# A change to a kernel

A Trainium2 kernel in raw Bass. Each change is traced through the code before it is run; then its result is given, and at the end why.

## The inputs

From the reference program:

~~~python
D_MODEL = 1024
BATCH = 1
SEQ = 256
DEPTH = 2
CHUNK = 64
Q_BLOCK = 128
ROPE_THETA = 500000.0
HEAD_DIM = 64
MLA_HEADS = 8
DIFF_HEADS = 4
FOX_HEADS = 4
D_MIX = (MLA_HEADS + DIFF_HEADS + FOX_HEADS) * HEAD_DIM
MLA_Q_RANK = 384
MLA_KV_RANK = 256
MLA_NOPE = 64
MLA_ROPE = 32
MLA_V = HEAD_DIM
DIFF_QK = HEAD_DIM // 2
DIFF_V = HEAD_DIM
DIFF_ROT = DIFF_QK // 4
DIFF_W = DIFF_HEADS * HEAD_DIM
FOX_W = FOX_HEADS * HEAD_DIM
IN_SPLITS = (MLA_Q_RANK, MLA_KV_RANK, MLA_ROPE,
             DIFF_W, DIFF_W, DIFF_W,
             FOX_W, FOX_W, FOX_W, FOX_HEADS)
IN_COLS = MLA_Q_RANK + MLA_KV_RANK + MLA_ROPE + 3 * DIFF_W + 3 * FOX_W + FOX_HEADS
N_EXPERTS = 16
N_GROUPS = 4
GROUP_SIZE = N_EXPERTS // N_GROUPS
TOP_K = 2
D_EXPERT = 512
DEEPNORM_ALPHA = (2 * DEPTH) ** 0.25
DEEPNORM_BETA = (8 * DEPTH) ** -0.25
LN_EPS = 1e-5
RMS_EPS = 1e-6
NEG_INF = -1e30
F32 = jnp.float32
D_FF = 2816
FFN_RESIDUAL = 0.5
SSD_HEADS = 16
SSD_HEAD_DIM = 64
SSD_GROUPS = 2
WINDOW = 128
def setup_inputs(seed=0):
    out = dict(first_inputs(seed))
    for name, value in second_inputs(seed + 1).items():
        if name != "x":
            out[name + "_2"] = value
    return out
def setup_inputs(seed=0):
    import zlib
    import numpy as np
    out = dict(_drawn_inputs(seed))
    spreads = {}
    factors = {'mla_q_norm_g': 8.0,
     'mla_kv_norm_g': 3.213,
     'diff_lam_k1': 3.323,
     'diff_subln_g': 2.715,
     'mem_norm_2': 7.332,
     'mem_knorm_2': 8.0,
     'ssd_conv_b_2': 3.858,
     'attn_bqkv_2': 4.569,
     'attn_qnorm_2': 7.84,
     'attn_knorm_2': 8.0,
     'attn_sinks_2': 18.825,
     'attn_bo_2': 4.142,
     'xattn_norm_2': 8.0,
     'xattn_qnorm_2': 8.0}
    for name, (base, spread) in spreads.items():
        noise = np.random.default_rng([zlib.crc32(name.encode()), seed]).standard_normal(out[name].shape)
        drawn = base * np.exp(spread * noise) if base else spread * noise
        out[name] = jnp.asarray(drawn.astype(out[name].dtype))
    for name, factor in factors.items():
        out[name] = (out[name] * factor).astype(out[name].dtype)
    return out
~~~

## The kernel

This version passes the check below. Parts that the changes do not touch are left out, as marked.

~~~python
from collections import Counter, namedtuple
from contextlib import ExitStack
import math
import numpy as np
import concourse.bass as bass
from concourse import mybir
F32 = mybir.dt.float32
F32R = mybir.dt.float32r
I32 = mybir.dt.int32
ACT = mybir.ActivationFunctionType
ALU = mybir.AluOpType
AXX = mybir.AxisListType.X
D, T, DEPTH, HD = 1024, 256, 2, 64
F, NE, FE = 2816, 16, 512
# ... lines 15 to 18 left out
NEG = -1e30
# ... lines 20 to 23 left out
IN_AT = {n: sum(IN_PARTS[m] for m in IN_ORDER[:i]) for i, n in enumerate(IN_ORDER)}
def constants():
# ... lines 26 to 28 left out
    out["zto"] = np.concatenate([np.zeros((128, 128)), (p[:, None] <= p[None, :]) * 1.0, np.ones((128, 128))], axis=1)
    k = np.arange(256)
    q1 = 128 + p
    out["mchunk"] = np.where(k[None, :] // 64 <= q1[:, None] // 64, 0.0, NEG)
    out["mframe"] = np.where(k[None, :] <= q1[:, None], 0.0, NEG)
    out["mseg"] = np.where(p[:, None] <= p[None, :], 0.0, NEG)
    fm = [500000.0 ** (-i / 32) for i in range(0, 32, 2)]
    fd = [500000.0 ** (-i / 8) for i in range(0, 8, 2)]
    out["invf"] = np.tile(np.array(fm + fd), (128, 1))
    out["iota"] = np.tile(np.arange(128), (128, 1))
    out["c4"] = np.tile(np.arange(4, 0, -1), (128, 1))
# ... lines 40 to 66 left out
        at, i = 64 * (h % 2) + 32 * (h // 2 % 2), h // 4
# ... lines 68 to 78 left out
    at, out = 0, {}
# ... lines 80 to 101 left out
    at = 0
# ... lines 103 to 108 left out
    return sum(c for _, c in ROWS[stage])
# ... lines 110 to 118 left out
def pack_moving(W, wide=512):
    K, N = W.shape
# ... lines 121 to 125 left out
    return np.stack([g, u], axis=1).reshape(-1)
# ... lines 127 to 166 left out
        at, cols = 0, {}
# ... lines 168 to 246 left out
    def tick(self, *keys, sem=None, by=1):
        sem = sem or self.name
        self.n[sem] += by
        for key in keys:
            self.K.at[key] = Mark(sem, self.n[sem])
        return self.K.sem[sem], by
# ... lines 253 to 255 left out
    def need(self, *keys):
        out = []
        for key in keys:
            if key is None or self.dry:
                continue
            if isinstance(key, list):
                out += self.need(*key)
                continue
            sem, value = key if isinstance(key, Mark) else self.K.at[key]
            if value > self.seen.get(sem, 0):
                self.seen[sem] = value
                out.append((self.K.sem[sem], value))
        return out
# ... lines 269 to 281 left out
        after = Counter(c.n)
# ... lines 283 to 309 left out
def woven(steps, width):
    going, left = [], list(steps)
    while going or left:
        if len(going) < width and left:
            going.append(left.pop(0))
        for gen in list(going):
            try:
                next(gen)
            except StopIteration:
                going.remove(gen)
        yield
def interleave(steps, width):
    run(woven(steps, width))
def run(steps):
    for _ in steps:
        pass
def mixed(main, side, places):
    at = 0
    for place in places:
        while at < place:
            next(main)
            at += 1
# ... lines 332 to 337 stand in the diff
        if x is None:
            places.append(len(steps))
        else:
            steps.append(x)
    return steps, places
def bc(ap, axis, n):
    ap = ap.unsqueeze(axis)
    shape = list(ap.shape)
    shape[axis] = n
    return ap.broadcast_to(shape)
def r3(ap, b):
    return ap.rearrange("p (a b) -> p a b", b=b)
# ... lines 350 to 352 left out
class Kernel:
# ... lines 354 to 365 left out
        self.gb_ = sb("gb_", 2 * D)
# ... lines 367 to 371 left out
        self.st = sb("st", 288)
# ... lines 373 to 376 left out
        self.bank = [ctx.enter_context(nc.psum_tensor(f"bank{i}", [128, 512], F32)) for i in range(8)]
# ... lines 378 to 380 left out
        self.at = {}
        self.ident = self.c("ident")
        self.zto = self.c("zto")
        self.tri, self.ones = self.zto[:, 128:256], self.zto[:, 256:384]
# ... lines 385 to 399 left out
    def c(self, name):
        a, n = CONST[name]
        return self.const[:, a:a + n]
# ... lines 403 to 410 left out
    def room(self, at, n, count=None):
# ... lines 412 to 417 left out
        name, at, n = self.chunks[i]
# ... lines 419 to 436 left out
    def split_dve(self, v, c):
        i = c.splits
        c.splits += 1
        if i >= len(self.chunks):
            return
        n = self.chunks[i][2]
        for p, (x, y) in enumerate(((0, n // 2), (n // 2, n))):
            for w in c.need(("ld", i, p), ("hi", i, p), ("used", i - NR) if i >= NR else None):
                v.wait_ge(*w)
            v.tensor_tensor(self.lo[i % NR][:, x:y], self.stage[(2 * i + p) % (2 * NS)][:, :y - x],
                            self.hi[i % NR][:, x:y].bitcast(F32), ALU.subtract).then_inc(
                *c.tick(("lo", i, p), sem="lo"))
    def pieces(self, c, name, Kd, N, wide=512):
        kt = Kd // 128
        turn = 0
        for n0, w, k0, n in plan_moving(Kd, N, wide):
            c.chunk(name)
            yield turn, n0, w, k0 + n == kt
            turn += k0 + n == kt
    def moving_pe(self, t, c, S, name, Kd, N, ready, free, src=None, turned=False, pairs=PAIRS, wide=512, quarters=False):
# ... lines 457 to 505 left out
    def pair_pe(self, t, c, S, name, f, bank, ready, free, turned=False):
# ... lines 507 to 543 left out
    def turn_pe(self, t, c, S, tag, src, kts, ready, free, b0=4, strip=None):
# ... lines 545 to 555 left out
    def turn_act(self, a, c, S, tag, kts, scale=None, free=None, hi=None, b0=4):
        hi = self.thi if hi is None else hi
        for n, k0 in enumerate(range(0, kts, 2)):
# ... lines 559 to 565 left out
            else:
                for j in range(kk):
                    a.activation(hi[:, (k0 + j) * T:(k0 + j + 1) * T], bank[:, j * T:(j + 1) * T], ACT.Copy,
                                 scale=self.vec(scale, k0 + j)).then_inc(*c.tick((S, tag, "hi", n)))
    def turn_dve(self, v, c, S, tag, kts, scale=None, free=None, hi=None, lo=None, b0=4):
# ... lines 571 to 588 left out
    def turned(S, tag, kts=8):
# ... lines 590 to 597 left out
        st = self.ln_st(tt)
# ... lines 599 to 604 left out
    def ln_pow(self, g, c, S, joined=False):
        for tt in range(2):
# ... lines 607 to 611 left out
        for tt in range(2):
# ... lines 613 to 625 left out
        for tt in range(2):
# ... lines 627 to 639 left out
    def rms_dve(self, v, c, S, tag, groups, width, eps, col):
        ss = self.st[:, col:col + groups]
        for w in c.need((S, tag, "ss")):
            v.wait_ge(*w)
        v.tensor_scalar(ss, ss, 1.0 / width, eps, ALU.mult, ALU.add).then_inc(*c.tick((S, tag, "ms")))
    def rms_pool(self, g, c, S, tag, groups, col):
        for w in c.need((S, tag, "ms")):
            g.wait_ge(*w)
        g.tensor_tensor(self.st[:, col + groups:col + 2 * groups], self.st[:, col:col + groups],
                        self.c("half")[:, :1].broadcast_to([128, groups]), ALU.pow).then_inc(*c.tick((S, tag, "r")))
    def rms_x_act(self, a, c, S, src, ready, junk):
        for tt in range(2):
            self.rms_act(a, c, S, ("n", tt), src[tt], 1, D, ready[tt], 64 + 8 * tt, junk)
    def rms_x_dve(self, v, c, S, src, out):
        for tt in range(2):
# ... lines 655 to 660 left out
        for tt in range(2):
# ... lines 662 to 677 left out
    def heads_act(self, a, c, S, tag, n, width, dst, banks, p0=0, free=None):
# ... lines 679 to 686 left out
    def heads_dve(self, v, c, S, tag, n, width, dst, banks, p0=0, free=None):
# ... lines 688 to 705 left out
        interleave([one(u) for u in range(n)], 2)
        return order
    def attention_pe(self, t, c, S, units, ready, free, sc, pt, lean=False, order=None):
# ... lines 709 to 752 left out
    def attention_dve(self, v, c, S, units, pt, st2=None, lean=False, order=None):
        for u, p in order or self.parts(len(units)):
            unit = units[u]
            H, nk = len(unit["heads"]), unit["nk"]
            per, nt, dv, scale = 512 // nk, nk // 128, unit["dv"], unit["scale"]
# ... lines 758 to 779 left out
                    v.tensor_scalar(b, m, -1.0, None, ALU.mult).then_inc(*c.tick((S, "bias", u)))
                else:
                    v.tensor_scalar(b, m, -scale, None, ALU.mult).then_inc(*c.tick((S, "bias", u)))
# ... lines 783 to 821 left out
    def attention_act(self, a, c, S, units, sc, pt, order=None):
# ... lines 823 to 842 left out
    def gated_pe(self, t, c, S, name, plan, ready, turned, free4, free0, aside=None, quad=False):
# ... lines 844 to 875 left out
    def gated_act(self, a, c, S, name, plan, at, gate=False, aside=None, quad=False):
# ... lines 877 to 894 left out
    def gated_pool(self, g, c, S, plan, at, gate, aside=None):
# ... lines 896 to 903 left out
    def gated_dve(self, v, c, S, name, plan, at, gate=False, aside=None, quad=False):
# ... lines 905 to 922 left out
    def add_dve(self, v, c, S, name, pair_turn, bias=None, split=True):
        turn, n0, w, full = pair_turn
        if split:
            self.split_dve(v, c)
        if not full:
            return
        for tt in range(2):
            x = self.x(tt)[:, n0:n0 + w]
            for y in c.need((S, name, "mm", turn, tt), c.last):
                v.wait_ge(*y)
            v.tensor_tensor(x, x, self.bank[PAIRS[turn % 2][tt]][:, :w], ALU.add).then_inc(
                *c.tick((S, name, "ev", turn, tt), (S, "x", tt), (S, "y", tt, turn)))
            if bias is not None:
                for y in c.need(c.last):
                    v.wait_ge(*y)
                v.tensor_tensor(x, x, bias[:, n0:n0 + w], ALU.add).then_inc(*c.tick((S, "x", tt)))
    def add_act(self, a, c, name):
        for _ in self.pieces(c, name, D, D):
# ... lines 941 to 945 left out
        for tt in range(2):
# ... lines 947 to 964 left out
        for tt in range(2):
# ... lines 966 to 974 left out
        for tt in range(2):
# ... lines 976 to 996 left out
        for tt in range(2):
            self.half_means_dve(v, c, S, tt)
    def begin_act(self, a, c):
        for _ in range(NR - 1):
# ... lines 1001 to 1003 left out
        xs = self.mixer_rooms()["y"]
        for tt in range(2):
# ... lines 1006 to 1020 left out
        at = q_at + 4096
        proj = self.room(0, IN_COLS, 2)
        R = {"proj": proj, "q": self.room(q_at, 768, 2), "kf": self.room(q_at + 1536, 768, 2),
             "v": self.room(q_at + 3072, 512, 2), "att": self.room(at, 1024, 4),
             "qT": self.room(at + 4096, 8 * T), "kT": self.room(at + 6144, 8 * T),
             "fqT": self.room(at + 8192, 4 * T), "fkT": self.room(at + 9216, 4 * T), "y": self.room(at + 8192, D, 2)}
# ... lines 1027 to 1037 left out
        R = self.mixer_rooms()
# ... lines 1039 to 1060 left out
        for tt, hs in ((0, range(8)), (1, range(4)), (1, range(4, 8))):
# ... lines 1062 to 1064 left out
        for tt in (0, 1):
# ... lines 1066 to 1068 left out
        for tt, hs in ((0, range(8)), (1, range(4)), (1, range(4, 8))):
# ... lines 1070 to 1080 left out
        for tt in range(2):
            self.rms_act(a, c, S, ("dn", tt), o[tt], 4, 64, (S, "o", 2), 80 + 8 * tt, self.gb_[:, 1088:1152])
    def diff_means_dve(self, v, c, S):
        for tt in range(2):
            self.rms_dve(v, c, S, ("dn", tt), 4, 64, 1e-6, 80 + 8 * tt)
    def diff_pow(self, g, c, S):
        for tt in range(2):
# ... lines 1088 to 1090 left out
        for tt in range(2):
# ... lines 1092 to 1100 left out
        S, (before, ln, src) = f"mix{l}", self.before_mixer(l)
        R = self.mixer_rooms()
# ... lines 1103 to 1110 left out
        for i, _ in enumerate(self.moving_pe(t, c, S, wi_a, D, 1024, x, [(None, None)] * 2, turned=True)):
# ... lines 1112 to 1162 left out
        S, (before, ln, src) = f"mix{l}", self.before_mixer(l)
        R = self.mixer_rooms()
# ... lines 1165 to 1192 left out
        def squares(g, n, width, ready, at):
            for tt in range(2):
                self.rms_act(a, c, S, ("lat", tt, g), self.col(proj, tt, n), 1, width, [x(tt) for x in ready], at + 16 * tt,
                             q[0][:, 0:width])
        for i, _ in enumerate(proj_in(wi_a, 1024, 0)):
# ... lines 1198 to 1272 left out
        for _ in self.pieces(c, wo_a, 512, D):
# ... lines 1274 to 1296 left out
        for tt in range(2):
# ... lines 1298 to 1328 left out
        S, (before, ln, src) = f"mix{l}", self.before_mixer(l)
        R = self.mixer_rooms()
# ... lines 1331 to 1362 left out
        def scaled(g, n, gain, at):
            for tt in range(2):
                r = self.st[:, at + 16 * tt + 1:at + 16 * tt + 2]
                for x in c.need((S, ("lat", tt, g), "r")):
                    v.wait_ge(*x)
                v.scalar_tensor_tensor(col(tt, n), col(tt, n), r, row(gain), ALU.mult, ALU.mult).then_inc(
                    *c.tick((S, "lat", g)))
        for i, _ in enumerate(proj_in(wi_a, 1024, 0)):
# ... lines 1371 to 1496 left out
        S = f"mix{l}"
        R = self.mixer_rooms()
        for i, at in ((0, 64), (1, 72)):
# ... lines 1500 to 1508 left out
        R = {"es": self.room(0, 2048), "xT": self.room(2048, 8 * T), "mm": self.room(4096, D, 2)}
# ... lines 1510 to 1527 left out
        S, R = f"moe{l}", self.moe_rooms(l)
# ... lines 1529 to 1531 left out
        for tt in range(2):
# ... lines 1533 to 1552 left out
        S, R = f"moe{l}", self.moe_rooms(l)
# ... lines 1554 to 1558 left out
        for tt in range(2):
# ... lines 1560 to 1587 left out
        S, R = f"moe{l}", self.moe_rooms(l)
# ... lines 1589 to 1613 left out
        S, R = f"moe{l}", self.moe_rooms(l)
# ... lines 1615 to 1698 left out
        S, R = f"moe{l}", self.moe_rooms(l)
# ... lines 1700 to 1702 left out
        self.ln_pow(g, c, S, joined=True)
# ... lines 1704 to 1708 left out
        S, R = f"moe{l}", self.moe_rooms(l)
# ... lines 1710 to 1739 left out
        S, R = f"moe{l}", self.moe_rooms(l)
# ... lines 1741 to 1743 left out
        for tt in range(2):
# ... lines 1745 to 1757 left out
        S, R = f"moe{l}", self.moe_rooms(l)
# ... lines 1759 to 1766 left out
        S, R = f"moe{l}", self.moe_rooms(l)
# ... lines 1768 to 1783 left out
        for tt in range(2):
# ... lines 1785 to 1793 left out
        S, R = f"moe{l}", self.moe_rooms(l)
# ... lines 1795 to 1799 left out
        S, R = f"moe{l}", self.moe_rooms(l)
# ... lines 1801 to 1887 left out
        S, R = f"moe{l}", self.moe_rooms(l)
# ... lines 1889 to 1925 left out
        S, R = f"moe{l}", self.moe_rooms(l)
# ... lines 1927 to 1991 left out
        for tt in range(2):
# ... lines 1993 to 2008 left out
    def ffn_pe(self, t, c, S):
        gain, before = self.FFN[S]
        free = self.freed(before)
        plan = plan_gated(F // 128)
# ... lines 2013 to 2026 left out
    def ffn_act(self, a, c, S):
        gain, before = self.FFN[S]
        plan = plan_gated(F // 128)
# ... lines 2030 to 2044 left out
    def ffn_dve(self, v, c, S):
        gain, before = self.FFN[S]
        plan = plan_gated(F // 128)
# ... lines 2048 to 2063 left out
        for tt in range(2):
# ... lines 2065 to 2094 left out
        S, before, wq, wo = f"cross{l}", ("ssd", "swa")[l], f"xwq{l}", f"xwo{l}"
        q, qT, P, pt = self.cross_rooms()
        free = self.freed(before)
# ... lines 2098 to 2102 left out
        for i, _ in enumerate(self.moving_pe(t, c, S, wq, D, D, n_lo, [free[0:2], free[2:4]], turned=True)):
# ... lines 2104 to 2106 left out
        for tt in range(2):
# ... lines 2108 to 2116 left out
        for tt in range(2):
# ... lines 2118 to 2138 left out
    def cross_act(self, a, c, l):
# ... lines 2140 to 2147 left out
        def heads(n):
            for w in c.need((S, ("h", n), "tp", 0)):
                a.wait_ge(*w)
            for i in range(2):
                a.activation(qT[:, (4 * n + i) * T:(4 * n + i + 1) * T], self.bank[4 + 2 * n][:, i * T:(i + 1) * T], ACT.Copy,
                             scale=self.vec(f"xqn{l}", i)).then_inc(*c.tick((S, ("h", n), "ev", 0)))
        for i, (turn, n0, w, full) in enumerate(self.pieces(c, wq, D, D)):
            self.split_act(a, c)
            if full:
                for tt in range(2):
                    for x in c.need((S, wq, "mm", turn, tt), (S, ("n", tt), "r")):
                        a.wait_ge(*x)
                    a.activation(q[tt][:, n0:n0 + w], self.bank[PAIRS[turn % 2][tt]][:, :w], ACT.Copy,
                                 scale=self.rstd(tt)).then_inc(
# ... lines 2162 to 2329 left out
    def swa_act(self, a, c):
# ... lines 2331 to 2341 left out
        def squares(n, name):
            for tt in range(2):
                x, H, _ = self.strip(n, tt)
                for w in c.need((S, name, "ev", 0, tt), (S, "fixed")):
                    a.wait_ge(*w)
                a.activation(R["sq"][n][tt][:, 0:64 * H], x, ACT.Square).then_inc(*c.tick((S, "sq", n, tt)))
# ... lines 2348 to 2374 left out
    def swa_dve(self, v, c):
# ... lines 2376 to 2378 left out
        bias = self.row("swa", "bqkv")
        self.raw_turn_dve(v, c, S, "mix_norm1")
        def dense_in(name, n0, pair, quarters=False):
            for turn, _, w, full in self.pieces(c, name, D, 512):
# ... lines 2383 to 2385 left out
                if full:
                    for tt in range(2):
                        for x in c.need((S, name, "mm", turn, tt), (S, "rows"), (S, ("n", tt), "r")):
                            v.wait_ge(*x)
                        v.scalar_tensor_tensor(qkv[tt][:, n0:n0 + w], self.bank[pair[tt]][:, :w], self.rstd(tt),
                                               bias[:, n0:n0 + w], ALU.mult, ALU.add).then_inc(*c.tick((S, name, "ev", turn, tt)))
                yield
        def dense_out(name, pairs, bias, quarters=False):
            for turn, n0, w, full in self.pieces(c, name, 512, D):
# ... lines 2395 to 2397 left out
                for tt in range(2):
# ... lines 2399 to 2403 left out
                    if bias is not None:
                        for y in c.need(c.last):
                            v.wait_ge(*y)
                        v.tensor_tensor(x, x, bias[:, n0:n0 + w], ALU.add).then_inc(*c.tick((S, "x", tt)))
# ... lines 2408 to 2418 left out
        def scaled(n):
            for tt in range(2):
                x, H, col = self.strip(n, tt)
                for w in c.need((S, ("q", n, tt), "r")):
                    v.wait_ge(*w)
                v.tensor_tensor(r3(x, 64), r3(x, 64), bc(self.st[:, col + H:col + 2 * H], 2, 64), ALU.mult).then_inc(
                    *c.tick((S, "qn", n, tt)))
        def doubled():
# ... lines 2427 to 2429 left out
            for tt in range(2):
# ... lines 2431 to 2434 left out
                v.tensor_tensor(r3(x, 64), r3(x, 64), bc(r, 2, 64), ALU.mult).then_inc(*c.tick())
                for w in c.need(c.last):
                    v.wait_ge(*w)
                v.tensor_tensor(R["kd"][tt].rearrange("p (h s d) -> p h s d", s=2, d=64), bc(r3(x, 64), 2, 2),
                                bc(bc(R["gain"], 1, 2), 1, H), ALU.mult).then_inc(*c.tick((S, "qn", "k", tt)))
# ... lines 2440 to 2476 left out
    def ssd_rooms(self):
        R = {"xr": self.room(0, D, 2), "xd": self.room(2 * D, D), "z": self.room(3 * D, D, 2),
             "cv": self.room(5 * D, 12 * T)}
        u_at = 5 * D + 12 * T
        R["U"] = self.room(u_at, 12 * 260).rearrange("p (c t) -> p c t", t=260)
        R["u"] = self.room(u_at + 3120, 2 * D)
        R["us"] = self.room(u_at + 3120, D, 2)
        R["sts"] = self.room(u_at + 3120 + 2 * D, D)
# ... lines 2485 to 2490 stand in the diff
        return R
    def ssd_pe(self, t, c):
        S = "ssd"
        R = self.ssd_rooms()
        cv, M = R["cv"], R["u"]
# ... lines 2496 to 2501 left out
        U = [(S, "U", f) for f in (2, 3, 4, 5)]
# ... lines 2503 to 2506 left out
        def pool():
# ... lines 2508 to 2511 left out
            for w in range(4):
# ... lines 2513 to 2519 left out
                m.then_inc(*c.tick((S, "band", w)))
# ... lines 2521 to 2525 left out
            for w in range(4):
                for n in range(2):
                    out = self.bank[w][:, n * T:(n + 1) * T]
                    for k in range(2):
                        ws = slice(((w * 2 + n) * 2 + k) * 128, ((w * 2 + n) * 2 + k + 1) * 128)
                        xs = slice((w * 2 + k) * T, (w * 2 + k + 1) * T)
                        t.matmul(out, hi[:, ws], self.thi[:, xs], start=(k == 0), stop=False)
                        t.matmul(out, hi[:, ws], self.tlo[:, xs], start=False, stop=False)
                        m = t.matmul(out, lo[:, ws], self.thi[:, xs], start=False, stop=(k == 1))
# ... lines 2535 to 2545 stand in the diff
                for w in c.need([(S, "conv", half * 4 + j) for j in range(4)], (S, "n", "lo", n)):
                    t.wait_ge(*w)
                for j in range(4):
                    k = half * 4 + j
                    m = t.transpose(self.bank[4 + n][:, j * 128:(j + 1) * 128], cv[:, k * T + tt * 128:k * T + tt * 128 + 128],
# ... lines 2551 to 2558 left out
            m.then_inc(*c.tick((S, "Bt", "tp")))
            for w in c.need((S, "xs", 1), (S, "conv", 10), (S, "conv", 11)):
                t.wait_ge(*w)
            for tt in range(2):
                for g in range(2):
                    m = t.matmul(self.bank[5][:, (2 * tt + g) * 128:(2 * tt + g + 1) * 128],
                                 cv[:, (8 + g) * T + tt * 128:(8 + g) * T + tt * 128 + 128],
# ... lines 2566 to 2572 stand in the diff
            t.matmul(bank[:, 0:16], self.tri, adt[:, 0:16], start=True, stop=True)
# ... lines 2574 to 2619 stand in the diff
                                [[(S, "out_pool", "ev", n, tt) for tt in range(2)] for n in range(2)], turned=True):
            pass
        c.end(S)
    def ssd_act(self, a, c):
        S = "ssd"
        R = self.ssd_rooms()
        cv, M, z = R["cv"], R["u"], R["z"]
        self.rms_turn_act(a, c, S, "ffn10", "mix_norm0", 0)
        def conv(f):
            for k in (2 * f, 2 * f + 1):
                for w in c.need((S, "taps", k)):
                    a.wait_ge(*w)
                a.activation(cv[:, k * T:(k + 1) * T], cv[:, k * T:(k + 1) * T], ACT.Silu,
                             bias=self.vec("conv_b", k)).then_inc(*c.tick((S, "conv", k)))
        for f in range(6):
# ... lines 2635 to 2638 left out
            a.activation(R["U"][:, 2 * f:2 * f + 2, 4:260], r3(self.bank[f % 4][:, :], T), ACT.Copy).then_inc(*c.tick())
            for k in (2 * f, 2 * f + 1):
                a.activation(cv[:, k * T:(k + 1) * T], self.bank[f % 4][:, (k % 2) * T:(k % 2 + 1) * T], ACT.Copy,
                             scale=self.vec("conv_w", 36 + k)).then_inc(*c.tick((S, "U", f)))
            if f > 1:
                conv(f - 2)
        for turn, n0, w, full in self.pieces(c, "ssd_z", D, D + 16, WZ):
# ... lines 2646 to 2648 left out
            if full:
                wz = min(w, D - n0)
                pair = PAIRS[(turn + 1) % 2]
                for tt in range(2):
                    for x in c.need((S, "ssd_z", "mm", turn, tt)):
                        a.wait_ge(*x)
                    if wz < w:
                        a.activation(R["dt"][tt], self.bank[pair[tt]][:, wz:w], ACT.Copy).then_inc(*c.tick((S, "dt")))
                    a.activation(z[tt][:, n0:n0 + wz], self.bank[pair[tt]][:, :wz], ACT.Silu).then_inc(
                        *c.tick((S, "ssd_z", "ev", turn, tt)))
        both, ea = R["both"], R["ea"]
        for w in c.need((S, "dtb")):
            a.wait_ge(*w)
        a.activation(both, both, ACT.Abs).then_inc(*c.tick())
        for w in c.need(c.last):
            a.wait_ge(*w)
        a.activation(both, both, ACT.Exp, scale=-1.0).then_inc(*c.tick())
        for w in c.need((S, "rows")):
            a.wait_ge(*w)
        a.activation(ea, self.row("ssd", "alog"), ACT.Exp).then_inc(*c.tick((S, "ea")))
        for w in c.need(c.last):
            a.wait_ge(*w)
        a.activation(both, both, ACT.Ln, bias=1.0).then_inc(*c.tick((S, "dln")))
        def pool():
            for turn, n0, w, full in self.pieces(c, "pool_in", D, D):
                self.split_act(a, c)
                if full:
                    for x in c.need((S, "pool_in", "mm", turn, 0)):
                        a.wait_ge(*x)
                    a.activation(R["us"][0][:, n0:n0 + w], self.bank[PAIRS[turn % 2][0]][:, :w], ACT.Copy).then_inc(
                        *c.tick((S, "pool_in", "ev", turn, 0)))
                yield
            for w in range(4):
                for x in c.need((S, "band", w)):
                    a.wait_ge(*x)
                a.activation(self.thi[:, w * 512:(w + 1) * 512], self.bank[w][:, :], ACT.Copy).then_inc(*c.tick((S, "phi", w)))
                yield
            c.chunk("pool_w")
            self.split_act(a, c)
            yield
            for w in range(4):
                for n in range(2):
                    k = 2 * w + n
                    for x in c.need((S, "pools")):
# ... lines 2693 to 2709 stand in the diff
                for w in c.need((S, "yd", tt, g), c.last):
                    a.wait_ge(*w)
                a.activation(R["sq"], R["y"][tt][:, g * 512:(g + 1) * 512], ACT.Square,
                             accum_out=self.st[:, col:col + 1]).then_inc(*c.tick((S, ("y", tt), "ss")))
        def core():
            for n in range(4):
                tt, half = n // 2, n % 2
                for w in c.need((S, "xs", "tp", n), (S, "taps", 11)):
                    a.wait_ge(*w)
                a.activation(R["xs"][tt][:, half * 512:half * 512 + 512], self.bank[4 + n][:, :], ACT.Copy).then_inc(
                    *c.tick((S, "xs", n)))
                if n % 2:
                    yield
# ... lines 2723 to 2732 stand in the diff
                a.wait_ge(*w)
# ... lines 2734 to 2765 stand in the diff
    def ssd_dve(self, v, c):
        S = "ssd"
        R = self.ssd_rooms()
        cv, M, z, xs, xr, y, dt = R["cv"], R["u"], R["z"], R["xs"], R["xr"], R["y"], R["dt"]
# ... lines 2770 to 2789 left out
        both, tmp = R["both"], R["tmp"]
        for w in c.need((S, "rows"), (S, "dt")):
            v.wait_ge(*w)
        v.tensor_tensor(r3(both, 16), r3(both, 16), bc(self.row("ssd", "dtb"), 1, 2), ALU.add).then_inc(*c.tick())
        for w in c.need(c.last):
            v.wait_ge(*w)
        v.tensor_scalar(tmp, both, 0.0, None, ALU.max).then_inc(*c.tick((S, "dtb")))
        def pool():
            for turn, n0, w, full in self.pieces(c, "pool_in", D, D):
                self.split_dve(v, c)
                if full:
                    for x in c.need((S, "pool_in", "mm", turn, 1)):
                        v.wait_ge(*x)
                    v.tensor_copy(R["us"][1][:, n0:n0 + w], self.bank[PAIRS[turn % 2][1]][:, :w]).then_inc(
                        *c.tick((S, "pool_in", "ev", turn, 1)))
                yield
            for w in range(4):
                sl = slice(w * 512, (w + 1) * 512)
                for x in c.need((S, "phi", w)):
                    v.wait_ge(*x)
                v.tensor_tensor(self.tlo[:, sl], self.bank[w][:, :], self.thi[:, sl].bitcast(F32), ALU.subtract).then_inc(
                    *c.tick((S, "plo", w)))
                yield
            c.chunk("pool_w")
            self.split_dve(v, c)
            yield
            for w in range(4):
                for n in range(2):
                    k = 2 * w + n
                    sl = slice(k * T, (k + 1) * T)
                    for x in c.need((S, "qhi", w)):
# ... lines 2821 to 2833 stand in the diff
                v.wait_ge(*w)
# ... lines 2835 to 2898 stand in the diff
                    v.tensor_tensor(r3(yy, 64), r3(x_, 64), bc(self.row("ssd", "dskip")[:, g * 8:g * 8 + 8], 2, 64),
                                    ALU.mult).then_inc(*c.tick())
                    for w in c.need((S, "ysum", "mm", tt, g), c.last):
                        v.wait_ge(*w)
                    v.tensor_tensor(yy, yy, self.bank[4 + g][:, :], ALU.add).then_inc(*c.tick((S, "ysum", tt, g)))
                    if tt == 1:
                        for w in c.need((S, "off", "mm", g)):
                            v.wait_ge(*w)
                        v.tensor_tensor(r3(x_, 64), r3(self.bank[6 + g][:, :], 64),
                                        bc(R["dfs"][:, g * 8:g * 8 + 8], 2, 64), ALU.mult).then_inc(*c.tick((S, "off", g)))
                        for w in c.need(c.last):
                            v.wait_ge(*w)
                        v.tensor_tensor(yy, yy, x_, ALU.add).then_inc(*c.tick())
# ... lines 2912 to 2941 stand in the diff
        c.end("in")
# ... lines 2943 to 2997 left out
    def ln_load(self, s, c, name, after, *done):
        for w in c.need(after):
            s.wait_ge(*w)
        s.dma_start(self.gb_[:, :], self.d[name].partition_broadcast(128)).then_inc(*c.tick(*done, sem="d_ln", by=16))
# ... lines 3002 to 3006 left out
    def sync(self, s, c, out):
# ... lines 3008 to 3020 left out
        for l in range(DEPTH):
            S, M = f"mix{l}", f"moe{l}"
# ... lines 3023 to 3031 left out
            s.dma_start(R["es"][0:16, :], self.d["esel"]).then_inc(*c.tick((M, "esel"), sem="d_late", by=16))
# ... lines 3033 to 3093 left out
~~~

## The check

Each version is built for the chip and then run in the instruction-level simulator with its race detector on. The run must end, and the outputs must be finite and agree with the reference within bounds. A version can fail by a data race, a semaphore race, a deadlock, NaN or inf, wrong values, a read of memory that it has not written, or a refusal by the build. The simulator fills memory that was never written with NaN and refuses most reads of bytes that still belong to an earlier tile.

## Change 1, to the kernel above

~~~diff
--- before.py
+++ after.py
@@ -332,6 +332,11 @@
         next(side)
     run(side)
     run(main)
+def ordered(plan, steps):
+    for x in plan:
+        next(steps[x])
+    for x in steps.values():
+        run(x)
 def placed(plan):
     steps, places = [], []
     for x in plan:
@@ -2485,6 +2490,7 @@
         R["xs"], R["Bt"], R["cb"] = self.room(u_at, D, 2), self.room(u_at + 2 * D, 256), self.room(u_at + 2 * D + 256, 512)
         R["y"], R["sq"] = self.room(5 * D, D, 2), self.room(0, 512)
         R["bands"] = self.rows[:, 640:640 + 8 * T]
+        R["nacs"] = self.st[:, 32:64]
         R["dt"] = [self.st[:, 0:16], self.st[:, 16:32]]
         R["both"], R["tmp"], R["ea"], R["adt"] = self.st[:, 0:32], self.st[:, 32:64], self.st[:, 64:80], self.st[:, 80:112]
         R["acs"], R["dfs"], R["dte"] = self.st[:, 112:144], self.st[:, 144:160], self.st[:, 160:176]
@@ -2535,11 +2541,7 @@
             m.then_inc(*c.tick(("used", i), (S, "pools"), sem="used"))
             yield
             yield
-            yield
-            for _ in range(3):
-                next(last)
-                yield
-                yield
+            yield from last
         def core():
             for n in range(4):
                 tt, half = n // 2, n % 2
@@ -2566,7 +2568,6 @@
                                  cv[:, (10 + g) * T + tt * 128:(10 + g) * T + tt * 128 + 128], start=True, stop=True)
             m.then_inc(*c.tick((S, "cb", "mm")))
             yield
-            yield
             for w in c.need((S, "adt"), (S, "xs", 2)):
                 t.wait_ge(*w)
             bank, adt = self.bank[6], R["adt"]
@@ -2574,46 +2575,48 @@
             t.matmul(bank[:, 16:32], self.tri, adt[:, 16:32], start=True, stop=True)
             t.matmul(bank[:, 32:48], self.ones, adt[:, 0:16], start=True, stop=True).then_inc(*c.tick((S, "cums")))
             yield
+            def seg(tt, hb, free):
+                for w in c.need((S, "ab", tt, hb), free):
+                    t.wait_ge(*w)
+                for j in range(4):
+                    at = hb * 512 + j * 128
+                    m = t.matmul(self.bank[4 + hb][:, j * 128:(j + 1) * 128], self.gb_[:, at:at + 128], self.tri,
+                                 start=True, stop=True)
+                m.then_inc(*c.tick((S, "seg", "mm", tt, hb)))
+            def ysum(tt, g):
+                for w in c.need((S, "M", tt, 2 * g), (S, "M", tt, 2 * g + 1), (S, "xr", tt), (S, "mexp", tt, g)):
+                    t.wait_ge(*w)
+                for j in range(8):
+                    h = g * 8 + j
+                    m = t.matmul(self.bank[4 + g][:, j * 64:(j + 1) * 64], M[:, h * 128:(h + 1) * 128],
+                                 R["xr"][tt][:, h * 64:(h + 1) * 64], start=True, stop=True)
+                m.then_inc(*c.tick((S, "ysum", "mm", tt, g)))
+            seg(0, 0, (S, "Bt"))
+            seg(0, 1, (S, "cb"))
+            yield
             for g in range(2):
-                for w in c.need((S, "xd"), (S, "cb"), (S, "dte") if g == 0 else (S, "xs", 3)):
+                for w in c.need((S, "xd"), (S, "Bt"), (S, "dte") if g == 0 else (S, "xs", 3)):
                     t.wait_ge(*w)
                 t.matmul(self.bank[6 + g][:, :], R["Bt"][:, g * 128:(g + 1) * 128], R["xd"][:, g * 512:(g + 1) * 512],
                          start=True, stop=True).then_inc(*c.tick((S, "st", "mm", g)))
             yield
-            for tt in range(2):
-                def quarter(tt, hb):
-                    yield
-                    for w in c.need((S, "ab", tt, hb), ((S, "ysum", 0, hb) if hb < 2 else (S, "seg", 0, hb)) if tt else
-                                    [(S, "Bt"), (S, "cb"), (S, "sts", 0), (S, "sts", 1)][hb]):
-                        t.wait_ge(*w)
-                    for j in range(4):
-                        at = hb * 512 + j * 128
-                        m = t.matmul(self.bank[4 + hb][:, j * 128:(j + 1) * 128], self.gb_[:, at:at + 128], self.tri,
-                                     start=True, stop=True)
-                    m.then_inc(*c.tick((S, "seg", "mm", tt, hb)))
-                    yield
-                    yield
-                    yield
-                    yield
-                for i, _ in enumerate(woven([quarter(tt, hb) for hb in range(4)], 4)):
-                    if i % 2:
-                        yield
-                for g in range(2):
-                    for w in c.need((S, "M", tt, 2 * g), (S, "M", tt, 2 * g + 1), (S, "xd"), (S, "seg", tt, g)):
-                        t.wait_ge(*w)
-                    for j in range(8):
-                        h = g * 8 + j
-                        m = t.matmul(self.bank[4 + g][:, j * 64:(j + 1) * 64], M[:, h * 128:(h + 1) * 128],
-                                     R["xr"][tt][:, h * 64:(h + 1) * 64], start=True, stop=True)
-                    m.then_inc(*c.tick((S, "ysum", "mm", tt, g)))
-                    if tt == 1:
-                        for w in c.need((S, "sts", 0), (S, "sts", 1), (S, "seg", 1, 2 + g)):
-                            t.wait_ge(*w)
-                        t.matmul(self.bank[6 + g][:, :], cv[:, (10 + g) * T + 128:(10 + g) * T + 256],
-                                 R["sts"][:, g * 512:(g + 1) * 512], start=True, stop=True).then_inc(*c.tick((S, "off", "mm", g)))
-                    yield
-        interleave([pool(), core()], 2)
-        run(last)
+            for hb in (2, 3):
+                seg(0, hb, (S, "sts", hb - 2))
+            yield
+            for g in range(2):
+                ysum(0, g)
+            yield
+            for hb in (2, 3, 0, 1):
+                seg(1, hb, (S, "ysum", 0, hb) if hb < 2 else (S, "mexp", 0, hb))
+            yield
+            for g in range(2):
+                ysum(1, g)
+                for w in c.need((S, "sts", 0), (S, "sts", 1), (S, "mexp", 1, 2 + g)):
+                    t.wait_ge(*w)
+                t.matmul(self.bank[6 + g][:, :], cv[:, (10 + g) * T + 128:(10 + g) * T + 256],
+                         R["sts"][:, g * 512:(g + 1) * 512], start=True, stop=True).then_inc(*c.tick((S, "off", "mm", g)))
+            yield
+        ordered("ppcpcpcpppcpcccppcpcpcpp", {"p": pool(), "c": core()})
         self.turn_rows_pe(t, c, S, "o", R["y"], [(S, "yn", 0), (S, "yn", 1)],
                      [(S, "ysum", 1, 0), (S, "ysum", 1, 1), (S, "off", 0), (S, "off", 1)])
         for _ in self.moving_pe(t, c, S, "out_ssd", D, D, self.turned(S, "o"),
@@ -2693,17 +2696,10 @@
                         a.wait_ge(*x)
                     a.activation(self.thi[:, k * T:(k + 1) * T], self.bank[w][:, n * T:(n + 1) * T], ACT.Copy,
                                  scale=self.vec("pool_scale", k)).then_inc(*c.tick((S, "qhi", w)))
-                if w % 2:
-                    yield
-            for _ in range(3):
-                next(last)
-                yield
-                yield
-        def out_pool():
+            yield
             for _ in self.pieces(c, "out_pool", D, D):
                 self.split_act(a, c)
                 yield
-        last = out_pool()
         def squares(tt):
             for g in range(2):
                 col = 176 + 8 * tt + g
@@ -2723,10 +2719,6 @@
             for w in c.need((S, "Bt", "tp")):
                 a.wait_ge(*w)
             a.activation(R["Bt"], self.bank[4][:, 0:256], ACT.Copy).then_inc(*c.tick((S, "Bt")))
-            for w in c.need((S, "cb", "mm")):
-                a.wait_ge(*w)
-            a.activation(R["cb"], self.bank[5][:, :], ACT.Copy).then_inc(*c.tick((S, "cb")))
-            yield
             yield
             dte = R["dte"]
             for w in c.need((S, "dte")):
@@ -2734,32 +2726,31 @@
             a.activation(dte, dte, ACT.Exp).then_inc(*c.tick((S, "dexp")))
             a.activation(R["dfs"], R["acs"][:, 16:32], ACT.Exp).then_inc(*c.tick((S, "dexp")))
             yield
+            def decay(tt, hb):
+                for w in c.need((S, "seg", "mm", tt, hb), (S, "acs"), (S, "ysum", "mm", 0, hb // 2) if tt else (S, "band", 3)):
+                    a.wait_ge(*w)
+                for j in range(4):
+                    h = hb * 4 + j
+                    a.activation(M[:, h * 128:(h + 1) * 128], self.bank[4 + hb][:, j * 128:(j + 1) * 128], ACT.Exp,
+                                 bias=R["nacs"][:, tt * 16 + h:tt * 16 + h + 1]).then_inc(*c.tick((S, "mexp", tt, hb)))
+            decay(0, 0)
+            decay(0, 1)
+            yield
             for g in range(2):
                 for w in c.need((S, "st", "mm", g)):
                     a.wait_ge(*w)
                 a.activation(R["sts"][:, g * 512:(g + 1) * 512], self.bank[6 + g][:, :], ACT.Copy).then_inc(*c.tick((S, "sts", g)))
             yield
-            for tt in range(2):
-                def quarter(tt, hb):
-                    yield
-                    yield
-                    yield
-                    yield
-                    m4 = M[:, hb * 512:(hb + 1) * 512]
-                    for w in c.need((S, "mseg", tt, hb)):
-                        a.wait_ge(*w)
-                    a.activation(m4, m4, ACT.Exp).then_inc(*c.tick((S, "mexp", tt, hb)))
-                    yield
-                for i, _ in enumerate(woven([quarter(tt, hb) for hb in range(4)], 4)):
-                    if i % 2:
-                        yield
-                    if tt and i == 0:
-                        squares(0)
-                for g in range(2):
-                    yield
-        interleave([pool(), core()], 2)
-        squares(1)
-        run(last)
+            decay(0, 2)
+            decay(0, 3)
+            yield
+            for hb in (2, 3, 0, 1):
+                decay(1, hb)
+            squares(0)
+            yield
+            squares(1)
+            yield
+        ordered("ppcpcpcpppcpcccpppcpcpp", {"p": pool(), "c": core()})
         self.turn_act(a, c, S, "o", 8, scale="ssd_norm")
         self.add_act(a, c, "out_ssd")
         c.end(S)
@@ -2821,13 +2812,10 @@
                         v.wait_ge(*x)
                     v.scalar_tensor_tensor(self.tlo[:, sl], self.bank[w][:, n * T:(n + 1) * T], self.vec("pool_scale", k),
                                            self.thi[:, sl].bitcast(F32), ALU.mult, ALU.subtract).then_inc(*c.tick((S, "qlo", w)))
-                if w % 2:
-                    yield
-            for _ in range(3):
-                self.add_dve(v, c, S, "out_pool", next(last))
+            yield
+            for p in self.pieces(c, "out_pool", D, D):
+                self.add_dve(v, c, S, "out_pool", p)
                 yield
-                yield
-        last = self.pieces(c, "out_pool", D, D)
         def scaled(tt):
             col = 176 + 8 * tt
             for w in c.need((S, ("y", tt), "r")):
@@ -2835,64 +2823,25 @@
             v.tensor_tensor(r3(y[tt], 512), r3(y[tt], 512), bc(self.st[:, col + 2:col + 4], 2, 512), ALU.mult).then_inc(
                 *c.tick((S, "yn", tt)))
         def core():
-            yield
-            yield
-            yield
             both, tmp, ea, adt, acs, dte = R["both"], R["tmp"], R["ea"], R["adt"], R["acs"], R["dte"]
-            for w in c.need((S, "dln"), c.last):
+            for w in c.need((S, "cb", "mm")):
                 v.wait_ge(*w)
-            v.tensor_tensor(both, both, tmp, ALU.add).then_inc(*c.tick())
-            for w in c.need((S, "ea")):
-                v.wait_ge(*w)
-            v.tensor_scalar(ea, ea, -1.0, None, ALU.mult).then_inc(*c.tick())
-            for w in c.need(c.last):
-                v.wait_ge(*w)
-            v.tensor_tensor(r3(adt, 16), r3(both, 16), bc(ea, 1, 2), ALU.mult).then_inc(*c.tick((S, "adt")))
-            yield
-            for w in c.need((S, "cums")):
-                v.wait_ge(*w)
-            v.tensor_copy(acs, self.bank[6][:, 0:32]).then_inc(*c.tick())
-            for w in c.need(c.last):
-                v.wait_ge(*w)
-            v.tensor_tensor(dte, self.bank[6][:, 32:48], acs[:, 0:16], ALU.subtract).then_inc(*c.tick((S, "dte")))
-            for tt in range(2):
-                for w in c.need((S, "xs", 2 * tt), (S, "xs", 2 * tt + 1)):
+            v.tensor_tensor(r3(R["cb"], 128), r3(self.bank[5][:, :], 128), bc(self.tri, 1, 4), ALU.mult).then_inc(
+                *c.tick((S, "cb")))
+            yield
+            def ab(tt, hb):
+                h4 = slice(tt * 16 + hb * 4, tt * 16 + hb * 4 + 4)
+                for w in c.need((S, "seg", "mm", 0, hb) if tt else (S, "adt")):
                     v.wait_ge(*w)
-                v.tensor_tensor(r3(xr[tt], 64), r3(xs[tt], 64), bc(dt[tt], 2, 64), ALU.mult).then_inc(*c.tick())
-            for w in c.need((S, "dexp"), c.last):
-                v.wait_ge(*w)
-            v.tensor_tensor(r3(R["xd"], 64), r3(xr[0], 64), bc(dte, 2, 64), ALU.mult).then_inc(*c.tick((S, "xd")))
-            yield
-            yield
-            for tt in range(2):
-                def quarter(tt, hb):
-                    h4 = slice(tt * 16 + hb * 4, tt * 16 + hb * 4 + 4)
-                    m3 = r3(M[:, hb * 512:(hb + 1) * 512], 128)
-                    for w in c.need((S, "seg", "mm", 0, hb) if tt else None):
-                        v.wait_ge(*w)
-                    v.tensor_copy(r3(self.gb_[:, hb * 512:(hb + 1) * 512], 128), bc(adt[:, h4], 2, 128)).then_inc(
-                        *c.tick((S, "ab", tt, hb)))
-                    yield
-                    yield
-                    for w in c.need((S, "seg", "mm", tt, hb), (S, "ysum", "mm", 0, hb // 2) if tt else (S, "band", 3)):
-                        v.wait_ge(*w)
-                    v.tensor_tensor(m3, r3(self.bank[4 + hb][:, :], 128), bc(acs[:, h4], 2, 128), ALU.subtract).then_inc(
-                        *c.tick((S, "seg", tt, hb)))
-                    yield
-                    yield
-                    yield
-                    g = hb // 2
-                    for w in c.need((S, "mexp", tt, hb), (S, "cb")):
-                        v.wait_ge(*w)
-                    v.tensor_tensor(m3, m3, bc(R["cb"][:, (2 * tt + g) * 128:(2 * tt + g + 1) * 128], 1, 4), ALU.mult).then_inc(
-                        *c.tick((S, "M", tt, hb)))
-                for i, _ in enumerate(woven([quarter(tt, hb) for hb in range(4)], 4)):
-                    if i % 2:
-                        yield
-                    if tt and i == 1:
-                        self.rms_dve(v, c, S, ("y", 0), 2, 512, 1e-6, 176)
-                    if tt and i == 6:
-                        scaled(0)
+                v.tensor_copy(r3(self.gb_[:, hb * 512:(hb + 1) * 512], 128), bc(adt[:, h4], 2, 128)).then_inc(
+                    *c.tick((S, "ab", tt, hb)))
+            def decayed(tt, hb):
+                m3, g = r3(M[:, hb * 512:(hb + 1) * 512], 128), hb // 2
+                for w in c.need((S, "mexp", tt, hb), (S, "cb")):
+                    v.wait_ge(*w)
+                v.scalar_tensor_tensor(m3, m3, 1.0, bc(R["cb"][:, (2 * tt + g) * 128:(2 * tt + g + 1) * 128], 1, 4),
+                                       ALU.min, ALU.mult).then_inc(*c.tick((S, "M", tt, hb)))
+            def summed(tt):
                 for g in range(2):
                     gs = slice(g * 512, (g + 1) * 512)
                     yy, x_ = y[tt][:, gs], xs[tt][:, gs]
@@ -2912,30 +2861,65 @@
                     for w in c.need(c.last):
                         v.wait_ge(*w)
                     v.tensor_tensor(yy, yy, z[tt][:, gs], ALU.mult).then_inc(*c.tick((S, "yd", tt, g)))
-                    yield
-        interleave([pool(), core()], 2)
-        self.split_dve(v, c)
-        self.rms_dve(v, c, S, ("y", 1), 2, 512, 1e-6, 184)
-        scaled(1)
+            for w in c.need((S, "dln")):
+                v.wait_ge(*w)
+            v.tensor_tensor(both, both, tmp, ALU.add).then_inc(*c.tick())
+            for w in c.need((S, "ea")):
+                v.wait_ge(*w)
+            v.tensor_scalar(ea, ea, -1.0, None, ALU.mult).then_inc(*c.tick())
+            for w in c.need(c.last):
+                v.wait_ge(*w)
+            v.tensor_tensor(r3(adt, 16), r3(both, 16), bc(ea, 1, 2), ALU.mult).then_inc(*c.tick((S, "adt")))
+            ab(0, 0)
+            ab(0, 1)
+            yield
+            for w in c.need((S, "cums")):
+                v.wait_ge(*w)
+            v.tensor_copy(acs, self.bank[6][:, 0:32]).then_inc(*c.tick())
+            for w in c.need(c.last):
+                v.wait_ge(*w)
+            v.tensor_tensor(dte, self.bank[6][:, 32:48], acs[:, 0:16], ALU.subtract).then_inc(*c.tick((S, "dte")))
+            v.tensor_scalar(R["nacs"], acs, -1.0, None, ALU.mult).then_inc(*c.tick((S, "acs")))
+            def steps(tt):
+                for w in c.need((S, "xs", 2 * tt), (S, "xs", 2 * tt + 1)):
+                    v.wait_ge(*w)
+                v.tensor_tensor(r3(xr[tt], 64), r3(xs[tt], 64), bc(dt[tt], 2, 64), ALU.mult).then_inc(*c.tick((S, "xr", tt)))
+            steps(0)
+            for w in c.need((S, "dexp"), c.last):
+                v.wait_ge(*w)
+            v.tensor_tensor(r3(R["xd"], 64), r3(xr[0], 64), bc(dte, 2, 64), ALU.mult).then_inc(*c.tick((S, "xd")))
+            ab(0, 2)
+            ab(0, 3)
+            yield
+            decayed(0, 0)
+            decayed(0, 1)
+            yield
+            decayed(0, 2)
+            decayed(0, 3)
+            for hb in (2, 3, 0, 1):
+                ab(1, hb)
+            steps(1)
+            yield
+            summed(0)
+            yield
+            for hb in (2, 3, 0, 1):
+                decayed(1, hb)
+            self.rms_dve(v, c, S, ("y", 0), 2, 512, 1e-6, 176)
+            scaled(0)
+            yield
+            summed(1)
+            self.rms_dve(v, c, S, ("y", 1), 2, 512, 1e-6, 184)
+            scaled(1)
+            yield
+        ordered("ppppcppcpcpccppcpcpcpp", {"p": pool(), "c": core()})
         self.turn_dve(v, c, S, "o", 8, scale="ssd_norm")
-        self.add_dve(v, c, S, "out_pool", next(last), split=False)
-        run(last)
         for p in self.pieces(c, "out_ssd", D, D):
             self.add_dve(v, c, S, "out_ssd", p)
         c.end(S)
     def ssd_pool(self, g, c):
         S = "ssd"
-        M = self.ssd_rooms()["u"]
         self.rms_x_pool(g, c, S)
-        mseg = self.c("mseg")
-        for tt in range(2):
-            for hb in range(4):
-                m3 = r3(M[:, hb * 512:(hb + 1) * 512], 128)
-                for w in c.need((S, "seg", tt, hb)):
-                    g.wait_ge(*w)
-                g.tensor_tensor(m3, m3, bc(mseg, 1, 4), ALU.add).then_inc(*c.tick((S, "mseg", tt, hb)))
-                if (tt, hb) == (1, 0):
-                    self.rms_pool(g, c, S, ("y", 0), 2, 176)
+        self.rms_pool(g, c, S, ("y", 0), 2, 176)
         self.rms_pool(g, c, S, ("y", 1), 2, 184)
         c.end(S)
     def tensor(self, t, c):
~~~

### Trace

1. The hunks in order:
- `ordered` is added: it steps generators by a plan string, then runs the remainder.
- `R["nacs"]` is added on `st[:, 32:64]`, the columns of `R["tmp"]`.
- PE: `yield from last`; `quarter` becomes `seg` and `ysum` on banks 4 to 7, with waits on `mexp` and `xr`; there is a new plan.
- ACT: the `cb` copy goes away; `decay` runs Exp from PSUM into `M` with bias `nacs`; there is a new plan.
- DVE: a masked `cb`, `ab`, `decayed`, `summed` and `steps`; the `seg` subtraction goes away; there is a new plan.
- Pool: the `mseg` adds go away and both `rms_pool` calls stay.

2. Can `next(steps[x])` in `ordered` run out? The DVE plan holds 14 p and 8 c. Its pool yields 4 (pool_in) + 4 (plo) + 1 (pool_w) + 1 (qlo) + 4 (out_pool) = 14. Its core yields after cb, adt, xd, decayed 0/1, decayed 2/3, summed(0), decayed(1) and summed(1), which is 8. The ACT plan holds 14 p and 9 c. Its pool is 14 again and its core is 2 + 1 + 1 + 1 + 1 + 1 + 1 + 1 = 9. The PE plan holds 14 p and 10 c. The printed core gives 8 beyond the transpose loop, so that loop must give 2. The pool needs 8 beyond its two tail yields and the four out_pool pieces. Those yields are in lines left out; four pool_in pieces and four bands would fit.

3. Is the arithmetic the same? `seg` gives sum over p of ab[p,m]·tri[p,n], which is acs[n] on every row m. The bias `nacs` adds -acs[m]. The old mask allowed m <= n, and `self.tri` is 1 on exactly that set, so multiplying `cb` by it masks the same entries. Where m <= n the exponent is at most about 0, because `adt` is negative, so min with 1.0 changes only rounding. Where m > n the exponent is positive and Exp may overflow to inf. `ALU.min` with 1.0 then gives 1, and the zero in `cb` gives 0. The product is finite. What stays open is an inf held in `M` between ACT and DVE, if the simulator objects to that in flight. Its size depends on `alog` and `dtb`, whose values are not printed.

4. Does `nacs` overwrite `tmp` too early? `tmp` is last read by `v.tensor_tensor(both, both, tmp, ALU.add)`. Before `adt` the DVE waits for `c.last`, a later tick on its own counter, so that add is complete. `nacs` comes after. It reads `acs` behind the wait that also guards `dte`. ACT waits for `(S,"acs")`, ticked by `nacs` itself, so the bias is written before it is read.

5. `cb`, bank 5. DVE waits for `cb mm` and reads the one PSUM tensor, with `tri` in SBUF broadcast to [128,4,128]; VectorE may take one PSUM tensor input, as the Trainium skill's PSUM page says. The destination overlaps `U`. `cb mm` waits for `xs 1`, and ACT wrote that after `(S,"taps",11)`, so the old data is finished with.

6. The banks, tile 0. `seg(0,0)` on bank 4 waits for `Bt`, ACT's read. `seg(0,1)` on bank 5 waits for `cb`, now DVE's read. The cums matmul on bank 6 waits for `xs 2`. The `st` matmul there waits for `dte`, after DVE's second read of bank 6, and `xd`. Bank 7 waits for `xs 3`. `seg(0,2)` and `seg(0,3)` wait for `sts 0` and `sts 1`. ACT is then the only reader of each seg bank. `ysum(0,g)` on bank 4+g names `(S,"mexp",0,g)`, exactly that bank's reader.

7. The banks, tile 1. `seg(1,2)` and `seg(1,3)` wait for `mexp` (0,2) and (0,3). `seg(1,0)` and `seg(1,1)` wait for DVE's `ysum` (0,0) and (0,1). `ysum(1,g)` waits for `mexp(1,g)`, and `off` on bank 6+g waits for `mexp(1,2+g)`. No bank × quadrant meets two engines without a wait, which the PSUM page requires.

8. `M` overlaps `us`. `decay(0,hb)` waits for `(S,"band",3)`, the last PE read of `us`. `decay(1,hb)` waits for `ysum mm (0, hb//2)`, the reader of that block. `decayed` waits for the last of four Exp ticks. `gb_` is rewritten by `ab(1,hb)` after `seg mm (0,hb)`. The first `ab` now sits right after `adt`; it waits for that result, and `dln` behind it covers earlier ACT work.

9. `xr[1]` is now written later. Could `y` or `sq` cross it? `sq` is room 0 to 512, the first half of `xr[0]`, not `xr[1]`. `squares(0)` waits for `yd(0,g)`, after `ysum mm(0,0)` read those columns. `y[0]` overlays `cv` blocks 0 to 3; both transposes of them must be done. `steps(1)` waits for `xs 2` and `xs 3` and stands before `summed(0)`. PE waits for `(S,"xr",tt)` in place of `xd`, which names the real operand.

10. Deadlock, with the step numbering of step 2. PE runs P1 P2 C1 P3 C2 P4 C3 P5–P7 C4 P8 C5 C6 C7 P9 P10 C8 P11 C9 P12 C10 P13 P14. ACT runs the same up to C7, then P9–P11 C8 P12 C9 P13 P14. DVE runs P1–P4 C1 P5 P6 C2 P7 C3 P8 C4 C5 P9 P10 C6 P11 C7 P12 C8 P13 P14.
- Start: DVE C1 needs PE C3, which needs only ACT C1 and conv. PE C4 needs DVE C2, behind plo 0 and 1, which need bands 0 and 1.
- Middle: DVE C3 ticks `dte` and later waits for `dexp`; ACT C4 waits only for `dte`. PE C6 needs `xd` (DVE C3); PE C7 needs `sts` (ACT C6). ACT C5 needs band 3 (PE P8). DVE C5 needs ACT C7.
- Late: PE C8 needs DVE C5. PE C9 needs DVE C6, which needs PE C8. ACT C8 needs PE C9 and DVE C6. DVE C7 needs ACT C8 for `mexp` and `ss`, and Pool for `r`. PE C10 needs DVE C7. DVE P12 needs PE P12, ahead of PE C10 and itself free of DVE C7.
- End: DVE C8 ticks `yd` before waiting for ACT C9. ACT C9 precedes ACT P13, and PE P14 can wait for that split without blocking C10.

11. The split stream. `begin_act` prepares `NR - 1` chunks, so a split at piece k serves chunk k + NR - 1 and waits for `used` of k - 1. Even with NR = 2, PE P12's chunk is split at ACT P11 (before C8) and DVE P11 (before C7), and PE P13's at P12 of both. Out_pool had 3 + 1 splits per engine and now has 4, so the count stays equal.

12. Pool: after `rms_x_pool` it waits only for `ms` of `("y",0)` and `("y",1)`, both ticked by `rms_dve`. The removed keys `(S,"seg",tt,hb)` and `mseg` have no reader in the printed lines. The last seg is now (1,1) rather than (1,3), and a later `ln_load` of `gb_`, if `sync` has one in the lines left out, may name one of them.

13. Weighing: the riskiest new access is ACT's Exp from banks 4 to 7 straight into `M`, closed by its three waits and by PE's `mexp` waits before reuse. The remaining doubts are a transient inf in the masked triangle, met by `ALU.min`, and the hidden yields and sync keys. No fault was established, so the forecast is a pass.

Verdict before the run: it passes the check (chance of passing: 80 in 100).

### Result

The version produced NaN or inf.

~~~text
NonfiniteError: dt.float32@bank5_set+128:[[512, 128], [1, 128]]_acted has 681 nonfinite elements, 4.156494140625%
~~~

## Trying a fix

Step 3 left this open: `decay(tt, 1)` with j = 1 (head 5, `bank5` offset 128) overflows in Exp, 681 of 16384 elements, before `ALU.min` acts. The exponent itself must stay bounded below the diagonal; forming it so in `ab` covers every head and adds no pass.

~~~diff
--- before.py
+++ after.py
@@ -2733,5 +2733,5 @@
                     h = hb * 4 + j
                     a.activation(M[:, h * 128:(h + 1) * 128], self.bank[4 + hb][:, j * 128:(j + 1) * 128], ACT.Exp,
-                                 bias=R["nacs"][:, tt * 16 + h:tt * 16 + h + 1]).then_inc(*c.tick((S, "mexp", tt, hb)))
+                                 scale=-1.0).then_inc(*c.tick((S, "mexp", tt, hb)))
             decay(0, 0)
             decay(0, 1)
@@ -2834,6 +2834,6 @@
                 for w in c.need((S, "seg", "mm", 0, hb) if tt else (S, "adt")):
                     v.wait_ge(*w)
-                v.tensor_copy(r3(self.gb_[:, hb * 512:(hb + 1) * 512], 128), bc(adt[:, h4], 2, 128)).then_inc(
-                    *c.tick((S, "ab", tt, hb)))
+                v.scalar_tensor_tensor(r3(self.gb_[:, hb * 512:(hb + 1) * 512], 128), bc(self.tri, 1, 4), -1.0,
+                                       bc(adt[:, h4], 2, 128), ALU.add, ALU.mult).then_inc(*c.tick((S, "ab", tt, hb)))
             def decayed(tt, hb):
                 m3, g = r3(M[:, hb * 512:(hb + 1) * 512], 128), hb // 2
~~~

Now `ab` holds -adt[p] where p > m and zero elsewhere. Times `tri` it sums to minus the decay over m < p <= n, and to zero where m >= n. With scale -1.0 the exponent is never positive, so Exp gives at most 1, and the masked `cb` still zeroes the lower triangle. Ticks, waits and rooms stay; `nacs` is merely unread. The risks are broadcast operands in `scalar_tensor_tensor` and a scheduling fault that the early stop hid. Chance of passing: 85 in 100.

The patched version passed the check.

The pass confirms that an exponent bounded in `ab` keeps Exp finite and that no second fault stops the check; the patched version was not run on a chip. The patch cures the fault for the check. It adds no order and no instruction. It gives up the use of `nacs` as bias: its computation remains for the tick `(S, "acs")`, and `ALU.min` with 1.0 is now redundant. No run tested either hunk alone.

## Why change 1 failed

The stated check fails a version for NaN or inf, and the message shows that this covers an intermediate ACT result, not only the outputs. Before the change, Pool added `mseg`, with `NEG` where m > n, ahead of Exp, so the masked entries became 0. By the code's arithmetic, inf or a huge finite value becomes 1 at `ALU.min` and then 0 at the masked `cb`, so a chip likely gives right values (not run).

On a chip. Only the checker objects to this; by the code and the pages no harm to the result on a chip follows (not run).

The trace in hindsight. Step 3 went wrong in its weighing. It reasoned from the masked product, "The product is finite", and put the size down to unprinted `alog` and `dtb`; step 13 ranked the inf as a doubt. The check's list of failures includes NaN and inf, and this was not applied to the ACT output.

The removed block was the evidence: Pool's `g.tensor_tensor(m3, m3, bc(mseg, 1, 4), ALU.add)` stood before `a.activation(m4, m4, ACT.Exp)`. Step 12 examined only the keys of that block, not its numeric job.

A mean |adt| near 0.7 over 127 steps is enough to pass about 88.7, where fp32 Exp overflows. |adt| is a softplus times exp(`alog`), and softplus of 0 is already 0.69, so with `alog` near or above 0 the risk was not remote.

The DVE counts, the PE plan's 14 p and 10 c, and the yields of ACT's core recount correctly.

To carry over. When a change moves a causal mask from before an Exp to after it, bound the exponent on the masked side; a later min or multiplication by zero does not keep the Exp's own output finite for a check that inspects intermediates.
